# Attention phase reordered: the last two query projections run chunk by chunk, query scales are finished per chunk, and the sample attention moves behind the first five prompt blocks with deferred cache loads

A Trainium2 kernel in Tile, reviewed for correctness before it was run.

## The reference

~~~python
import math
import jax, jax.numpy as jnp
from jax import lax
import numpy as np
D_MODEL = 1024
BATCH = 1
SEQ = 1024
DEPTH = 1
DEC_BATCH = 8
DEC_SEQ = 4
PAST_LEN = 2048
PAGE_SIZE = 128
HEAD_DIM = 64
MIX_WIDTH = D_MODEL
ATT_WIDTH = MIX_WIDTH // 2
CONV_DIM = MIX_WIDTH - ATT_WIDTH
N_Q_HEADS = ATT_WIDTH // HEAD_DIM
N_KV_HEADS = 2
GQA_GROUP = N_Q_HEADS // N_KV_HEADS
CONV_GROUPS = CONV_DIM // HEAD_DIM
CONV_WIDTH = 3
WINDOW = 128
BLOCK = 128
N_BUCKETS = 32
MAX_DISTANCE = 128
D_FF = 2816
D_PLE = 256
RMS_EPS = 1e-6
IN_COLS = ATT_WIDTH + 2 * N_KV_HEADS * HEAD_DIM + 3 * CONV_DIM
NEG_INF = -1e30
kernel_name = "hybrid_swa_shortconv_macaron_decoder_step"
def _rms(x, g):
    x32 = x.astype(jnp.float32)
    y = x32 * lax.rsqrt(jnp.mean(x32 * x32, axis=-1, keepdims=True) + RMS_EPS)
    return y.astype(x.dtype) * g
def _swiglu(h, w_gate, w_up, w_down):
    return (jax.nn.silu(h @ w_gate) * (h @ w_up)) @ w_down
def _rel_bucket(dist):
    max_exact = N_BUCKETS // 2
    d = jnp.maximum(dist, 0)
    df = jnp.maximum(d, 1).astype(jnp.float32)
    large = max_exact + (jnp.log(df / max_exact) / math.log(MAX_DISTANCE / max_exact)
                         * (N_BUCKETS - max_exact)).astype(jnp.int32)
    large = jnp.minimum(large, N_BUCKETS - 1)
    return jnp.where(d < max_exact, d, large)
def _rel_bias(table, dist):
    b = table[_rel_bucket(dist)]
    qn, kn = dist.shape
    return jnp.transpose(b, (2, 0, 1)).reshape(N_KV_HEADS, GQA_GROUP, qn, kn)
def _sink_attention(q, k, v, bias, mask, sinks):
    s = jnp.einsum('...qhgd,...khd->...hgqk', q, k).astype(jnp.float32) * (HEAD_DIM ** -0.5)
    s = jnp.where(mask, s + bias.astype(jnp.float32), NEG_INF)
    sink = sinks.astype(jnp.float32)[..., None, None]
    m = jnp.maximum(jnp.max(s, axis=-1, keepdims=True), sink)
    e = jnp.exp(s - m)
    w = e / (jnp.sum(e, axis=-1, keepdims=True) + jnp.exp(sink - m))
    return jnp.einsum('...hgqk,...khd->...qhgd', w.astype(v.dtype), v)
def _attn_prompt(q, k, v, table, sinks):
    B, T = q.shape[:2]
    nb = T // BLOCK
    qb = q.reshape(B, nb, BLOCK, N_KV_HEADS, GQA_GROUP, HEAD_DIM)
    kb = k.reshape(B, nb, BLOCK, N_KV_HEADS, HEAD_DIM)
    vb = v.reshape(B, nb, BLOCK, N_KV_HEADS, HEAD_DIM)
    pad = jnp.zeros_like(kb[:, :1])
    kc = jnp.concatenate([jnp.concatenate([pad, kb[:, :-1]], axis=1), kb], axis=2)
    vc = jnp.concatenate([jnp.concatenate([pad, vb[:, :-1]], axis=1), vb], axis=2)
    qi = jnp.arange(BLOCK)[:, None]
    kj = jnp.arange(2 * BLOCK)[None, :]
    dist = qi + BLOCK - kj
    valid_key = (jnp.arange(nb)[:, None, None] * BLOCK - BLOCK + kj[None]) >= 0
    mask = (dist >= 0)[None] & (dist < WINDOW)[None] & valid_key
    bias = _rel_bias(table, dist)
    o = _sink_attention(qb, kc, vc, bias, mask[None, :, None, None], sinks)
    return o.reshape(B, T, ATT_WIDTH)
def _attn_sample(q, k_new, v_new, k_cache, v_cache, table, sinks):
    Bd, S = q.shape[:2]
    W = k_cache.shape[1]
    kc = jnp.concatenate([k_cache, k_new], axis=1)
    vc = jnp.concatenate([v_cache, v_new], axis=1)
    dist = jnp.arange(S)[:, None] + W - jnp.arange(W + S)[None, :]
    mask = (dist >= 0) & (dist < WINDOW)
    bias = _rel_bias(table, dist)
    qg = q.reshape(Bd, S, N_KV_HEADS, GQA_GROUP, HEAD_DIM)
    o = _sink_attention(qg, kc, vc, bias, mask, sinks)
    return o.reshape(Bd, S, ATT_WIDTH), kc[:, -W:], vc[:, -W:]
def _short_conv(u, buf, w_conv):
    T = u.shape[1]
    full = jnp.concatenate([buf, u], axis=1)
    y = w_conv[0] * full[:, 0:T]
    for j in range(1, CONV_WIDTH):
        y = y + w_conv[j] * full[:, j:j + T]
    return y, full[:, -(CONV_WIDTH - 1):]
def _layer(x, pe, lw, rel_bias, k_cache=None, v_cache=None, conv_buf=None):
    (g1, w1g, w1u, w1d, gm, w_in, qn, kn, sinks, w_conv, w_out,
     g2, w2g, w2u, w2d, gp, wpg, wpp) = lw
    B, T, _ = x.shape
    x = x + 0.5 * _swiglu(_rms(x, g1), w1g, w1u, w1d)
    z = _rms(x, gm) @ w_in
    o1 = ATT_WIDTH
    o2 = o1 + N_KV_HEADS * HEAD_DIM
    o3 = o2 + N_KV_HEADS * HEAD_DIM
    o4 = o3 + CONV_DIM
    o5 = o4 + CONV_DIM
    q = _rms(z[..., :o1].reshape(B, T, N_Q_HEADS, HEAD_DIM), qn)
    k = _rms(z[..., o1:o2].reshape(B, T, N_KV_HEADS, HEAD_DIM), kn)
    v = z[..., o2:o3].reshape(B, T, N_KV_HEADS, HEAD_DIM)
    gate_b = z[..., o3:o4]
    gate_c = z[..., o4:o5]
    h = z[..., o5:]
    sinks_g = sinks.reshape(N_KV_HEADS, GQA_GROUP)
    if k_cache is None:
        att = _attn_prompt(q, k, v, rel_bias, sinks_g)
        w = min(WINDOW, T)
        k_state, v_state = k[:, T - w:], v[:, T - w:]
        conv_buf = jnp.zeros((B, CONV_WIDTH - 1, CONV_DIM), x.dtype)
    else:
        att, k_state, v_state = _attn_sample(q, k, v, k_cache, v_cache, rel_bias, sinks_g)
    cv, conv_state = _short_conv(gate_c * h, conv_buf, w_conv)
    x = x + jnp.concatenate([att, gate_b * cv], axis=-1) @ w_out
    x = x + 0.5 * _swiglu(_rms(x, g2), w2g, w2u, w2d)
    x = x + jax.nn.sigmoid(_rms(x, gp) @ wpg) * (pe @ wpp)
    return x, k_state, v_state, conv_state
def setup_inputs(seed: int = 0) -> dict:
    key = jax.random.key(seed)
    ks = jax.random.split(key, 32)
    f32 = jnp.float32
    def nrm(k, shape, scale):
        return jax.random.normal(k, shape, f32) * scale
    def gain(k, shape):
        return 1.0 + 0.05 * jax.random.normal(k, shape, f32)
    win = min(WINDOW, PAST_LEN)
    D = D_MODEL
    return {
        "x_prompt": nrm(ks[0], (BATCH, SEQ, D), 1.0),
        "x_sample": nrm(ks[1], (DEC_BATCH, DEC_SEQ, D), 1.0),
        "p_prompt": nrm(ks[2], (DEPTH, BATCH, SEQ, D_PLE), 1.0),
        "p_sample": nrm(ks[3], (DEPTH, DEC_BATCH, DEC_SEQ, D_PLE), 1.0),
        "cache_k": nrm(ks[4], (DEPTH, DEC_BATCH, win, N_KV_HEADS, HEAD_DIM), 1.0),
        "cache_v": nrm(ks[5], (DEPTH, DEC_BATCH, win, N_KV_HEADS, HEAD_DIM), 1.0),
        "state_conv": nrm(ks[6], (DEPTH, DEC_BATCH, CONV_WIDTH - 1, CONV_DIM), 1.0),
        "rel_bias": nrm(ks[7], (N_BUCKETS, N_Q_HEADS), 0.5),
        "g_ffn1": gain(ks[8], (DEPTH, D)),
        "w1_gate": nrm(ks[9], (DEPTH, D, D_FF), D ** -0.5),
        "w1_up": nrm(ks[10], (DEPTH, D, D_FF), D ** -0.5),
        "w1_down": nrm(ks[11], (DEPTH, D_FF, D), D_FF ** -0.5),
        "g_mix": gain(ks[12], (DEPTH, D)),
        "w_in": nrm(ks[13], (DEPTH, D, IN_COLS), D ** -0.5),
        "q_norm": gain(ks[14], (DEPTH, HEAD_DIM)),
        "k_norm": gain(ks[15], (DEPTH, HEAD_DIM)),
        "sinks": nrm(ks[16], (DEPTH, N_Q_HEADS), 1.0),
        "w_conv": nrm(ks[17], (DEPTH, CONV_WIDTH, CONV_DIM), CONV_WIDTH ** -0.5),
        "w_out": nrm(ks[18], (DEPTH, MIX_WIDTH, D), MIX_WIDTH ** -0.5),
        "g_ffn2": gain(ks[19], (DEPTH, D)),
        "w2_gate": nrm(ks[20], (DEPTH, D, D_FF), D ** -0.5),
        "w2_up": nrm(ks[21], (DEPTH, D, D_FF), D ** -0.5),
        "w2_down": nrm(ks[22], (DEPTH, D_FF, D), D_FF ** -0.5),
        "g_ple": gain(ks[23], (DEPTH, D)),
        "w_ple_gate": nrm(ks[24], (DEPTH, D, D), D ** -0.5),
        "w_ple_proj": nrm(ks[25], (DEPTH, D_PLE, D), D_PLE ** -0.5),
    }
def reference(x_prompt, x_sample, p_prompt, p_sample, cache_k, cache_v, state_conv, rel_bias,
              g_ffn1, w1_gate, w1_up, w1_down, g_mix, w_in, q_norm, k_norm, sinks, w_conv, w_out,
              g_ffn2, w2_gate, w2_up, w2_down, g_ple, w_ple_gate, w_ple_proj):
    xp, xs = x_prompt, x_sample
    kp_l, vp_l, cp_l, ks_l, vs_l, cs_l = [], [], [], [], [], []
    for i in range(DEPTH):
        lw = (g_ffn1[i], w1_gate[i], w1_up[i], w1_down[i], g_mix[i], w_in[i], q_norm[i], k_norm[i],
              sinks[i], w_conv[i], w_out[i], g_ffn2[i], w2_gate[i], w2_up[i], w2_down[i],
              g_ple[i], w_ple_gate[i], w_ple_proj[i])
        xp, kp, vp, cp = _layer(xp, p_prompt[i], lw, rel_bias)
        xs, ksn, vsn, csn = _layer(xs, p_sample[i], lw, rel_bias,
                                   k_cache=cache_k[i], v_cache=cache_v[i], conv_buf=state_conv[i])
        kp_l.append(kp); vp_l.append(vp); cp_l.append(cp)
        ks_l.append(ksn); vs_l.append(vsn); cs_l.append(csn)
    k_win_prompt = jnp.stack(kp_l)
    v_win_prompt = jnp.stack(vp_l)
    conv_prompt = jnp.stack(cp_l)
    k_win_sample = jnp.stack(ks_l)
    v_win_sample = jnp.stack(vs_l)
    conv_sample = jnp.stack(cs_l)
    return (xp, xs, k_win_prompt, v_win_prompt, conv_prompt, k_win_sample, v_win_sample, conv_sample)
_drawn_inputs = setup_inputs
def setup_inputs(seed=0):
    import zlib
    import numpy as np
    out = dict(_drawn_inputs(seed))
    spreads = {}
    factors = {'q_norm': 8.0, 'sinks': 8.0, 'g_ffn2': 3.669, 'g_ple': 7.761}
    for name, (base, spread) in spreads.items():
        noise = np.random.default_rng([zlib.crc32(name.encode()), seed]).standard_normal(out[name].shape)
        drawn = base * np.exp(spread * noise) if base else spread * noise
        out[name] = __import__('jax').numpy.asarray(drawn.astype(out[name].dtype))
    for name, factor in factors.items():
        out[name] = (out[name] * factor).astype(out[name].dtype)
    return out
~~~

## The kernel before

This version passed the check below.

Parts that the change does not touch are left out, as marked.

~~~python
from contextlib import ExitStack
import concourse.bass as bass
import concourse.tile as tile
from concourse import mybir
from concourse._compat import with_exitstack
F32 = mybir.dt.float32
F32R = mybir.dt.float32r
I32 = mybir.dt.int32
AF = mybir.ActivationFunctionType
ALU = mybir.AluOpType
AX = mybir.AxisListType
P = 128
D = 1024
KT = 8
SEQ = 1024
NS = 32
NT = 1056
NB = 8
FF = 22
EPS = 1e-6
NEG = -1e30
CS = [0, 384, 768]
CW = [384, 384, 288]
CT = [3, 3, 3]
HC = 528
HH = 264
LEAD = 3
TBL = 383
PITCH = 8 * TBL
G1, GM, G2, GP = 0, 8, 16, 24
WC = 32
GQ, GK = 44, 45
SK, SKS = 46, 54
BD = 56
BO = 64
NVEC = 66
HALF = [slice(0, 64), slice(64, 128)]
ARENA = 49152
OPAT = [
# ... lines 40 to 42 left out
WAT = {5: 31680, 4: 32704, 6: 33728, 7: 34752, 1: 37888, 2: 38912, 3: 39936}
WS = 40960
WRAW = 43008
GAT, NG = 46080, 5
THAT = 48720
PAIRS = 11
UNITS = (1, 2, 3, 5, 6, 7, 4)
PAIRAT = [
# ... lines 51 to 55 left out
DWAT = {5: 31680, 4: 32704, 6: 33728, 7: 34752, 1: 37888, 2: 38656, 3: 39424}
DWS = 40960
DRAW = 42496
W0AT = 7920
FRAG = [1056 * k + 528 for k in (0, 4, 1, 5, 2, 6, 3)]
LASTAT = 40192
FLUSH = [
# ... lines 63 to 65 left out
RES = {4: (2, 0), 7: (1, 0), 8: (2, 1), 9: (3, 0), 10: (0, 0), 11: (1, 1), 12: (3, 1), 13: (0, 1)}
KORD = (1, 5, 2, 6, 3, 7, 0, 4)
XNAT = [
# ... lines 69 to 72 left out
UAT = [40512, 14848, 31680, 33728]
URAW = [42560, 43584]
URAW2 = [6144, 7168]
MIXAT = [0, 3072, 42560]
SLOT = [21504 + 1056 * i for i in range(9)] + [46720, 47776]
# ... lines 78 to 82 left out
):
    nc = tc.nc
    PS = bass.MemoryType.PSUM
    const = ctx.enter_context(tc.tile_pool(name="const", bufs=1))
    work = ctx.enter_context(tc.tile_pool(name="work", bufs=2))
    small = ctx.enter_context(tc.tile_pool(name="small", bufs=2))
    dram = ctx.enter_context(tc.tile_pool(name="dram", bufs=1, space=bass.MemoryType.DRAM))
    mm = ctx.enter_context(tc.tile_pool(name="mm", bufs=5, space=PS))
    sm = ctx.enter_context(tc.tile_pool(name="sm", bufs=3, space=PS))
# ... lines 92 to 100 left out
    X = [xr[:, k] for k in range(KT)]
# ... lines 102 to 107 left out
    def wtile(name, shape=None, dt=F32):
        return work.tile(shape or [P, HC], dt, name=name, tag="wk", bufs=6)
    def psb(pool=None):
        return (pool or mm).tile([P, 512], F32, name="ps", tag="ps")
# ... lines 112 to 114 left out
    flags = set()
    def after(d, fn):
        queue.append((now[0] + d, seq[0], fn))
        seq[0] += 1
    def run_first():
        queue.sort(key=lambda q: q[:2])
        queue.pop(0)[2]()
    def need(flag):
        while flag not in flags:
            run_first()
    RAW, HL = 2, 4
# ... lines 126 to 151 left out
    def wget(i):
# ... lines 153 to 155 left out
        return parts[i]
    def wdone(i):
        assert i == st["done"], (i, st)
        parts.pop(i)
        st["done"] += 1
    def tick(split=True):
        now[0] += 1
        if split and can_split():
# ... lines 164 to 172 left out
    UNIT = {}
# ... lines 174 to 181 left out
    xs_d = dram.tile([P, KT, NT], F32, name="xs_d")
    xm_d = dram.tile([P, KT, NT], F32, name="xm_d")
    hd = dram.tile([6, P, NT], F32, name="hd")
    hop = dram.tile([PAIRS, 7, P, NT], F32, name="hop")
    pp_d = dram.tile([P, KT, NT], F32, name="pp_d")
    vec = const.tile([P, NVEC], F32, name="vec")
    ident = const.tile([P, P], F32, name="ident")
    ones = const.tile([P, 1], F32, name="ones")
# ... lines 190 to 213 left out
    def small_chain(ms, y, n):
        rsqrt_chain((ms, y, small.tile([P, n], F32, name="nt", tag=f"nt{n}", bufs=1 if n > 6 else 2)))
# ... lines 216 to 219 left out
    def square(c, k):
        W = CW[c]
# ... lines 222 to 228 left out
    def xn_tiles(c):
        W = CW[c]
# ... lines 231 to 242 left out
    def norm_r(c, name, s):
        W = CW[c]
        r = small.tile([P, 3], F32, name="pr", tag=f"pr{c}", bufs=1)
        def sums():
            p2 = psb(sm)
            ms = small.tile([P, 3], F32, name="pms", tag="pms")
# ... lines 249 to 270 left out
    def proj(u, c):
        wh, wl = wget(u)
        ps = psb()
        W = CW[c]
# ... lines 275 to 277 left out
    OPS = (1, 5, 2, 6, 7, 3, 4)
# ... lines 279 to 518 left out
    def n_stat(c):
        acc = nacc[c]
        p2 = psb(sm)
        ms = small.tile([P, 2, 3], F32, name="nms", tag="nms")
        r = small.tile([P, 2, 3], F32, name="nr", tag="nr")
# ... lines 524 to 705 left out
    class Down:
# ... lines 707 to 710 left out
        def load(self, pr, *ops):
            for o in ops:
                nc.gpsimd.dma_start(out=unit(pr, o), in_=hop[pr, UNITS.index(o)])
        def residual(self, m, c):
            t = wtile("res")
            s = slice(c * HC, (c + 1) * HC)
            nc.sync.dma_start(out=t, in_=self.src[:, m, s])
            return lambda: nc.gpsimd.tensor_tensor(out=X[m][:, s], in0=X[m][:, s], in1=t, op=ALU.add)
        def first(self, q):
            ld = self.load
# ... lines 721 to 725 left out
        def run(self, prev):
# ... lines 727 to 732 left out
            for i, f in enumerate(FLUSH):
                nxt = None
                for c in range(2):
                    if c and i + 1 < len(FLUSH):
                        nxt = self.w[i + 1]
                        nxt.sums()
                    done = (lambda r=f[0], c=c: self.hook(r, c)) if last_row[f[0]] == i and f[0] else None
                    q = DownQuad(w, c, f, done)
                    if c:
# ... lines 742 to 745 left out
                        for pr in range(f[1], f[2]):
                            if last_use[pr] == i and pr + 4 < PAIRS:
                                for o in UNITS:
                                    q.then.setdefault(o, []).append(lambda pr=pr, o=o: self.load(pr + 4, o))
                    if i in (4, 5) and c:
                        src = from_hd(10, i - 4)
                    if i in (5, 6) and c == 0:
                        hops.extend(hop_last(10, i - 5, src))
                    if i == len(FLUSH) - 1 and c:
                        q.then[2] = [split_one]
                    if c == 0:
# ... lines 757 to 761 left out
                    prev = q
                    if c and i + 2 < len(FLUSH):
                        self.w[i + 2] = self.weights(i + 2)
                    if (i, c) in ((len(FLUSH) - 2, 1), (len(FLUSH) - 1, 0)):
                        st["end"] = self.end - 3 * c
                        pump_dma()
                w = nxt
            segment(None, prev)
            self.hook(0, 0)
            split_one()
            self.hook(0, 1)
    tb_d = dram.tile([8, TBL], F32, name="tb_d")
    rep_d = dram.tile([P, PITCH], F32, name="rep_d")
    bs_d = dram.tile([P, 2, 132], F32, name="bs_d")
    def bias_table():
        tb = const.tile([33, 8], F32, name="tb")
        oh = wtile("oh", shape=[33, TBL])
        nc.gpsimd.dma_start(out=tb, in_=table)
        nc.gpsimd.dma_start(out=oh, in_=onehot)
        ps = psb(sm)
        nc.tensor.matmul(ps[:8, :TBL], lhsT=tb, rhs=oh, start=True, stop=True)
        t = wtile("tbv", shape=[8, TBL])
        nc.vector.tensor_copy(out=t, in_=ps[:8, :TBL])
        nc.gpsimd.dma_start(out=tb_d, in_=t)
        flat = tb_d.rearrange("h m -> (h m)")
        nc.gpsimd.dma_start(out=rep_d, in_=flat.unsqueeze(0).broadcast_to([P, PITCH]))
    pv = peT.rearrange("p (k t) -> p k t", k=2)
    PL = 14784
# ... lines 790 to 796 left out
    def pe_load(raw, src, s):
        for k in range(2):
            nc.sync.dma_start(out=raw[k][:, s], in_=src(k)[:, s])
    def pe_split(raw, hi, lo, s):
        for k in range(2):
# ... lines 802 to 804 left out
    def pe_group(m, c):
        o = pout[pn[0] % 4]
        pn[0] += 1
        for h in range(2):
# ... lines 809 to 817 left out
            else:
                nc.vector.tensor_copy(out=o[:, h * HH:(h + 1) * HH], in_=ps[:, :HH])
        nc.sync.dma_start(out=pp_d[:, m, c * HC:(c + 1) * HC], in_=o)
    wsrc = lambda k: wpp[k]
    psrc = lambda k: pv[:, k]
# ... lines 823 to 826 left out
    for k in range(KT):
        (nc.scalar if k % 2 else nc.sync).dma_start(out=chunk(k, 0), in_=xin[:, k, 0:HC])
    pe_load(praw, psrc, t1_)
    pe_load(qraw, wsrc, s1)
# ... lines 831 to 842 left out
    for k in range(KT):
        nc.sync.dma_start(out=chunk(k, 1), in_=xin[:, k, HC:NT])
    for m in range(4):
        pe_group(m, 1)
# ... lines 847 to 854 left out
    def norm_hook(g, xm):
        def hook(r, ch):
# ... lines 857 to 859 left out
            for c in ((0,), (1, 2))[ch]:
                for m in (r, r + 4):
                    square(c, m)
            if ch and xm:
                for m in (r, r + 4):
                    nc.sync.dma_start(out=xm_d[:, m], in_=X[m])
        return hook
    def first_units(U, name, g, evac):
# ... lines 868 to 871 left out
        def group(u, c):
            ps = proj(U + u, c)
            if c == 2:
                wdone(U + u)
            tick(c == 2)
            return ps
        a = group(0, 0)
# ... lines 879 to 902 left out
    dp = Down(w1d, xin, norm_hook(GM, True), 4)
    dp.run(gate_up(w1gu, G1, lw1, chunk1_steps(G1), dp))
    mix = [at("mix", MIXAT[c], KT * CW[c]).rearrange("p (k w) -> p k w", k=KT) for c in range(3)]
    U0 = UNIT["win"]
    ks = [slot(0, [P, 1056], F32R, "ks0"), slot(10, [P, 1056], F32R, "ks1")]
    kend = at("kend", 31520, 160)
    vtm = slot(1, [P, 8, P], F32, "vtm")
    vsm = at("vsm", 44864, P, rows=NS)
    bias = [slot(2 + kv, [P, 4, 256], F32, f"bias{kv}") for kv in range(2)]
    kct = slot(6, [P, 8, P], F32, "kct")
    vct = slot(8, [P, 8, P], F32, "vct")
    misc = at("misc", 31008, 512)
    bs = misc[:, 0:264].rearrange("p (k w) -> p k w", k=2)
    qs = misc[:, 264:392].rearrange("p (i t) -> p i t", t=NS)
    bn = misc[:, 392:456].rearrange("p (k b t) -> p k b t", k=2, t=4)
    sst = at("sst", 14592, 64).rearrange("p (i b s) -> p i b s", i=4, b=8)
    rep_f = rep_d.rearrange("q m -> (q m)")
    rows = rep_f[127:127 + 127 * (PITCH - 1)].rearrange("(q r) -> q r", r=PITCH - 1)
    lastrow = rep_f[127 + 127 * (PITCH - 1):]
    for h in range(8):
        o = h * TBL
        nc.gpsimd.dma_start(out=bias[h // 4][:127, h % 4], in_=rows[:, o:o + 256])
        nc.gpsimd.dma_start(out=bias[h // 4][127:128, h % 4], in_=lastrow[o:o + 256].unsqueeze(0))
        nc.gpsimd.dma_start(
            out=bs_d[(h % 4) * NS:(h % 4 + 1) * NS, h // 4].rearrange("(b t) k -> b t k", t=4),
            in_=rows[0:4, o:o + 132].unsqueeze(0).broadcast_to([8, 4, 132]),
        )
    nc.gpsimd.dma_start(out=bs, in_=bs_d)
    nc.gpsimd.dma_start(out=kct, in_=kcT.rearrange("p (b w) -> p b w", b=8))
    nc.gpsimd.dma_start(out=vct, in_=vc.rearrange("p (b w) -> p b w", b=8))
    nc.sync.dma_start(out=sst, in_=stT.rearrange("p (i b s) -> p i b s", i=4, b=8))
    nc.sync.dma_start(out=kwsT[:, :, 0:124], in_=kct[:, :, 4:128])
    nc.sync.dma_start(out=vws.rearrange("b w c -> w b c")[0:124], in_=vct[4:128])
    bo = vec[:, BO:BO + 2]
    def k_evac(c, ps):
        W = CW[c]
        kg = wtile("kg")
        sq = wtile("ksq")
        nc.vector.tensor_tensor(out=kg[:, :W], in0=ps[:, :W], in1=rbc("nm", c), op=ALU.mult)
        nc.scalar.activation(out=sq[:, :W], in_=kg[:, :W], func=AF.Square)
        def stat():
            p2 = psb(sm)
            ms = small.tile([P, 3, 2], F32, name="kms", tag="kms")
            r = small.tile([P, 3, 2], F32, name="kr", tag="kr")
            nc.vector.memset(ms, 1.0)
            for i, o, n in tiles_of(c):
                nc.tensor.matmul(p2[:n, 2 * i:2 * i + 2], lhsT=sq[:, o:o + n], rhs=bo, start=True, stop=True)
            nf = 3 if c < 2 else 2
            nc.vector.tensor_scalar(out=ms[:, :nf], in0=p2[:, :2 * nf].rearrange("p (i h) -> p i h", h=2), scalar1=1.0 / 64, scalar2=EPS, op0=ALU.mult, op1=ALU.add)
            if nf < 3:
                nc.vector.tensor_scalar(out=ms[:NS, 2], in0=p2[:NS, 4:6], scalar1=1.0 / 64, scalar2=EPS, op0=ALU.mult, op1=ALU.add)
            small_chain(ms.rearrange("p i h -> p (i h)"), r.rearrange("p i h -> p (i h)"), 6)
            def bc():
                p3 = psb(sm)
                for i, o, n in tiles_of(c):
                    for kv in range(2):
                        nc.tensor.matmul(p3[kv * 64:(kv + 1) * 64, o:o + n], lhsT=r[:n, i, kv:kv + 1].broadcast_to([n, 64]), rhs=ident[:n, :n], start=True, stop=True)
                nc.vector.scalar_tensor_tensor(out=kg[:, :W], in0=kg[:, :W], scalar=vec[:, GK:GK + 1], in1=p3[:, :W], op0=ALU.mult, op1=ALU.mult)
                sl = slice(CS[c], CS[c] + W)
                for kv in range(2):
                    own, other = HALF[kv], HALF[1 - kv]
                    nc.scalar.copy(out=ks[kv][own, sl], in_=kg[own, :W])
                    nc.vector.tensor_tensor(out=ks[kv][other, sl], in0=kg[own, :W], in1=ks[kv][own, sl].bitcast(F32), op=ALU.subtract)
                flags.add(("k", c))
                if c == 2:
                    nc.scalar.copy(out=kend, in_=kg[:, 128:288])
                    nc.sync.dma_start(out=kwpT, in_=kend[:, 0:P])
                    nc.sync.dma_start(out=kwsT[:, :, 124:128], in_=kend[:, P:].rearrange("p (b s) -> p b s", s=4))
            after(2, bc)
        after(2, stat)
    def v_evac(c, ps):
        W = CW[c]
        vT = wtile("vT")
        nc.vector.tensor_tensor(out=vT[:, :W], in0=ps[:, :W], in1=rbc("nm", c), op=ALU.mult)
        def tr():
# ... lines 978 to 981 left out
            nc.scalar.copy(out=vtm[:, 3 * c:3 * c + nf], in_=p2[:, :nf * P].rearrange("p (i d) -> p i d", d=P))
            flags.add(("v", c))
            if c == 2:
                nc.scalar.copy(out=vsm, in_=p2[:NS, 256:384])
                nc.sync.dma_start(out=vwp, in_=vtm[:, 7])
                for b in range(8):
                    nc.sync.dma_start(out=vws[b, 124:128], in_=vsm[4 * b:4 * b + 4])
        after(2, tr)
    msq = at("msq", 14656, 72).rearrange("p (t i h) -> p t i h", t=9, i=4)
    rq = at("rq", 14728, 72).rearrange("p (t i h) -> p t i h", t=9, i=4)
    nc.vector.memset(msq, 1.0)
    def q_evac(i, c, ps):
        W = CW[c]
        sq = wtile("qsq")
        z = wtile("qz")
        nc.vector.tensor_tensor(out=z[:, :W], in0=ps[:, :W], in1=rbc("nm", c), op=ALU.mult)
        nc.scalar.activation(out=sq[:, :W], in_=z[:, :W], func=AF.Square)
        nc.scalar.activation(out=mix[c][:, i], in_=z[:, :W], func=AF.Identity, scale=vec[:, GQ:GQ + 1])
        def stat():
            p2 = psb(sm)
            for t, o, n in tiles_of(c):
                nc.tensor.matmul(p2[:n, 2 * t:2 * t + 2], lhsT=sq[:, o:o + n], rhs=bo, start=True, stop=True)
            nf = 3 if c < 2 else 2
            nc.vector.tensor_scalar(out=msq[:, 3 * c:3 * c + nf, i], in0=p2[:, :2 * nf].rearrange("p (t h) -> p t h", h=2), scalar1=1.0 / 64, scalar2=EPS, op0=ALU.mult, op1=ALU.add)
            if nf < 3:
                nc.vector.tensor_scalar(out=msq[:NS, 8, i], in0=p2[:NS, 4:6], scalar1=1.0 / 64, scalar2=EPS, op0=ALU.mult, op1=ALU.add)
            flags.add(("q", i, c))
            if i == 3 and c == 2:
                rqf = rq.rearrange("p t i h -> p (t i h)")
                small_chain(msq.rearrange("p t i h -> p (t i h)"), rqf, 72)
                nc.vector.tensor_scalar(out=rqf, in0=rqf, scalar1=0.125, scalar2=None, op0=ALU.mult)
                after(1, q_sample)
        after(2, stat)
    def q_sample():
        p2 = psb(sm)
        for i in range(4):
            for kv in range(2):
                nc.tensor.matmul(p2[kv * 64:(kv + 1) * 64, i * NS:(i + 1) * NS], lhsT=rq[:NS, 8, i, kv:kv + 1].broadcast_to([NS, 64]), rhs=ident[:NS, :NS], start=True, stop=True)
        nc.vector.tensor_tensor(out=qs, in0=mix[2][:, 0:4, 256:288], in1=p2[:, :P].rearrange("p (i t) -> p i t", t=NS), op=ALU.mult)
        for kv in range(2):
            nc.vector.tensor_tensor(
                out=bn[:, kv], in0=bs[:, kv, 128:132].unsqueeze(1).broadcast_to([P, 8, 4]),
                in1=vec[:, BD:BD + 8].unsqueeze(2).broadcast_to([P, 8, 4]), op=ALU.add,
            )
        flags.add("qs")
    tasks = []
    def block_tasks(b):
        c, qo = b // 3, (b % 3) * P
        k0 = (b - 1) * P if b else 0
        kw = 256 if b else P
        bo_ = 256 - kw
        S, PT, cell = [None, None], [None, None], {}
        def split():
            qh = slot(8, [P, 4, 2, P], F32R, "qh")
            ql = at("ql", 31008, 512, F32R).rearrange("p (i q) -> p i q", i=4)
            cell["q"] = qh, ql
            for kv in range(2):
                own, other = HALF[kv], HALF[1 - kv]
                q = mix[c][own, :, qo:qo + P][:, 0:4]
                nc.scalar.copy(out=qh[own, :, kv], in_=q)
                nc.scalar.copy(out=qh[other, :, kv], in_=q)
                nc.vector.tensor_tensor(out=ql[own], in0=q, in1=qh[own, :, kv].bitcast(F32), op=ALU.subtract)
        def scores(half):
            pss = [psb(sm), psb(sm)]
            qh, ql = cell["q"]
            keys = slice(k0, k0 + kw)
            for ii in range(2):
                i = 2 * half + ii
                for kv in range(2):
                    out = pss[kv][:, ii * 256:ii * 256 + kw]
                    nc.tensor.matmul(out, lhsT=qh[:, i, kv], rhs=ks[kv][:, keys], start=True, stop=False)
                for kv in range(2):
                    out = pss[kv][:, ii * 256:ii * 256 + kw]
                    nc.tensor.matmul(out, lhsT=ql[HALF[kv], i], rhs=ks[kv][HALF[kv], keys], start=False, stop=True)
            for kv in range(2):
                if half == 0:
                    S[kv] = slot(4 + kv, [P, 4, 256], F32, "S")
                s = S[kv]
                for ii in range(2):
                    i = 2 * half + ii
                    nc.vector.scalar_tensor_tensor(out=s[:, i, :kw], in0=pss[kv][:, ii * 256:ii * 256 + kw], scalar=rq[:, b, i, kv:kv + 1], in1=bias[kv][:, i, bo_:], op0=ALU.mult, op1=ALU.add)
                if half == 1:
                    softmax(kv)
        def softmax(kv):
            s = S[kv]
            mx = small.tile([P, 4], F32, name="mx", tag="mx")
# ... lines 1068 to 1070 left out
            dm = small.tile([P, 4], F32, name="dm", tag="dm")
            nm = small.tile([P, 4], F32, name="nm", tag="nm")
            den = small.tile([P, 4], F32, name="den", tag="den")
            nc.vector.tensor_tensor(out=dm, in0=sk, in1=mx, op=ALU.subtract)
            nc.vector.tensor_scalar(out=nm, in0=mx, scalar1=-1.0, scalar2=None, op0=ALU.mult)
            nc.scalar.activation(out=dm, in_=dm, func=AF.Exp)
            for i in range(4):
                nc.scalar.activation(out=s[:, i, :kw], in_=s[:, i, :kw], func=AF.Exp, bias=nm[:, i:i + 1], accum_out=den[:, i:i + 1])
            nc.vector.tensor_tensor(out=den, in0=den, in1=dm, op=ALU.add)
            nc.vector.reciprocal(out=den, in_=den)
            nc.gpsimd.tensor_tensor(out=s[:, :, :kw], in0=s[:, :, :kw], in1=den.unsqueeze(2).broadcast_to([P, 4, kw]), op=ALU.mult)
        def trans(kv):
            pt = slot(6 + kv, [P, 2, 512], F32, "PT")
            PT[kv] = pt
            for kt in range(kw // P):
# ... lines 1086 to 1088 left out
                (nc.scalar.copy if kt else nc.vector.tensor_copy)(out=pt[:, kt], in_=ps)
        def av():
            ps = psb(sm)
            nk = kw // P
# ... lines 1093 to 1096 left out
            nc.scalar.copy(out=mix[c][:, 0:4, qo:qo + P], in_=ps.rearrange("p (i q) -> p i q", q=P))
            flags.add(("att", b))
        return [(0, split), (1, lambda: scores(0)), (2, lambda: scores(1)), (3, lambda: trans(0)), (4, lambda: trans(1)), (7, av)]
    def sample_tasks():
        S, PT = [None, None], [None, None]
        def scores(kv):
            need("qs")
            r_ = slice(kv * 64, kv * 64 + 64)
            s = slot(4 + kv, [P, 8, 132], F32, "Ss")
            S[kv] = s
            lhs = qs[r_].rearrange("p i t -> p (i t)")
            for half in range(2):
                ps = psb(sm)
                nc.tensor.matmul(ps, lhsT=lhs, rhs=kct[r_, 4 * half:4 * half + 4].rearrange("p b w -> p (b w)"), start=True, stop=True)
                for b in range(4 * half, 4 * half + 4):
                    nc.vector.scalar_tensor_tensor(out=s[:, b, :P], in0=ps[:, (b % 4) * P:(b % 4 + 1) * P], scalar=vec[:, BD + b:BD + b + 1], in1=bs[:, kv, :P], op0=ALU.add, op1=ALU.add)
            ps = psb(sm)
            nc.tensor.matmul(ps[:, :NS], lhsT=lhs, rhs=kend[r_, P:], start=True, stop=True)
            nc.vector.tensor_tensor(out=s[:, :, P:], in0=ps[:, :NS].rearrange("p (b t) -> p b t", t=4), in1=bn[:, kv], op=ALU.add)
            mx = small.tile([P, 1], F32, name="smx", tag="smx")
            dm = small.tile([P, 1], F32, name="sdm", tag="sdm")
            nm = small.tile([P, 1], F32, name="snm", tag="snm")
            den = small.tile([P, 1], F32, name="sden", tag="sden")
# ... lines 1120 to 1123 left out
            nc.vector.tensor_tensor(out=dm, in0=sk, in1=mx, op=ALU.subtract)
            nc.vector.tensor_scalar(out=nm, in0=mx, scalar1=-1.0, scalar2=None, op0=ALU.mult)
            nc.scalar.activation(out=dm, in_=dm, func=AF.Exp)
            nc.scalar.activation(out=sf, in_=sf, func=AF.Exp, bias=nm, accum_out=den)
            nc.vector.tensor_tensor(out=den, in0=den, in1=dm, op=ALU.add)
            nc.vector.reciprocal(out=den, in_=den)
            nc.vector.tensor_scalar(out=sf, in0=sf, scalar1=den, scalar2=None, op0=ALU.mult)
        def trans(kv):
            pt = slot(6 + kv, [P, 8, P], F32, "PTs")
            ptn = wtile("ptn", shape=[NS, P])
            PT[kv] = (pt, ptn)
            for half in range(2):
                ps = psb(sm)
                for b in range(4):
                    nc.tensor.transpose(out=ps[:, b * P:(b + 1) * P], in_=S[kv][:, 4 * half + b, :P], identity=ident)
                (nc.scalar.copy if half else nc.vector.tensor_copy)(out=pt[:, 4 * half:4 * half + 4], in_=ps.rearrange("p (b q) -> p b q", q=P))
            new = wtile("pnew", shape=[P, 8, 4])
            nc.vector.tensor_copy(out=new, in_=S[kv][:, :, P:])
            ps = psb(sm)
            nc.tensor.transpose(out=ps[:NS, :P], in_=new.rearrange("p b t -> p (b t)"), identity=ident)
            nc.vector.tensor_copy(out=ptn, in_=ps[:NS, :P])
        def av():
            ps = psb(sm)
            both = [slice(kv * 64, kv * 64 + 64) for kv in range(2)]
            for b in range(8):
                for kv, r_ in enumerate(both):
                    nc.tensor.matmul(ps[r_, :P], lhsT=vct[:, b, r_], rhs=PT[kv][0][:, b], start=(b == 0), stop=False)
            for kv, r_ in enumerate(both):
                nc.tensor.matmul(ps[r_, :P], lhsT=vsm[:, r_], rhs=PT[kv][1], start=False, stop=True)
            nc.scalar.copy(out=mix[2][:, 0:4, 256:288], in_=ps[:, :P].rearrange("p (i t) -> p i t", t=NS))
            flags.add(("att", 8))
        return [(0, lambda: scores(0)), (1, lambda: scores(1)), (5, lambda: trans(0)), (6, lambda: trans(1)), (8, av)]
    def later(lst, t0):
        for d, fn in lst:
            after(t0 + d, fn)
    def kvq_evac(u, c, ps):
        if u == 0:
            k_evac(c, ps)
        elif u == 1:
            v_evac(c, ps)
        else:
            q_evac(u - 2, c, ps)
        if u == 1 and c == 1:
            st["end"] = 26
    first_units(U0, "nm", GM, kvq_evac)
    for i in range(2, 4):
        for c in range(3):
            ps = proj(U0 + 2 + i, c)
            q_evac(i, c, ps)
            tick()
        wdone(U0 + 2 + i)
    in_order(False)
    t0 = 3
    order = ["s", 0, 1, 2, 3, 4, 5, 6, 7]
    PERIOD = 3
    sched = t0
    half_after = []
    att = []
    h0 = 2
    for b in order:
        lst = sample_tasks() if b == "s" else block_tasks(b)
        for d, fn in lst:
            att.append((h0 + d, len(att), fn))
        h0 += 4 if b != "s" else 9
    att.sort(key=lambda a: a[:2])
    hnow = [0]
    def half():
        hnow[0] += 1
        while att and att[0][0] <= hnow[0]:
            att.pop(0)[2]()
    def proj2(u, c):
        wh, wl = wget(u)
        ps = psb()
        W = CW[c]
        for k in range(KT):
            ks = slice(k * P, (k + 1) * P)
            nc.tensor.matmul(ps[:, :W], lhsT=wh[:, ks], rhs=xnh[c][k], start=(k == 0), stop=False)
            nc.tensor.matmul(ps[:, :W], lhsT=wl[:, ks], rhs=xnh[c][k], start=False, stop=False)
            nc.tensor.matmul(ps[:, :W], lhsT=wh[:, ks], rhs=xnl[c][k], start=False, stop=(k == KT - 1))
            if k == 3:
                half()
        return ps
    def split_mix(c):
        W = CW[c]
        xn_tiles(c)
        def one(k0):
            for k in range(k0, k0 + 2):
                nc.scalar.copy(out=xnh[c][k], in_=mix[c][:, k])
                nc.vector.tensor_tensor(out=xnl[c][k], in0=mix[c][:, k], in1=xnh[c][k].bitcast(F32), op=ALU.subtract)
            if k0 + 2 < KT:
                after(1, lambda: one(k0 + 2))
            else:
                flags.add(("mx", c))
        def begin():
            for b in [3 * c, 3 * c + 1, 3 * c + 2]:
                while ("att", b) not in flags:
                    att.pop(0)[2]()
            one(0)
        after(1, begin)
    ucol = at("ucol", 35776, 72).rearrange("p (i n) -> p i n", i=4)
    for i in range(4):
        uc, uh, ub = (U0 + 6 + 3 * i + n for n in range(3))
        w = [vec[:, WC + 3 * i + n:WC + 3 * i + n + 1] for n in range(3)]
        carry = None
        for c in range(3):
            W = CW[c]
            ps = proj2(uc, c)
            if c == 2:
                wdone(uc)
            cg = wtile("cg")
            rb = rbc("nm", c)
            nc.vector.tensor_tensor(out=cg[:, :W], in0=ps[:, :W], in1=rb, op=ALU.mult)
            nc.gpsimd.tensor_tensor(out=cg[:, :W], in0=cg[:, :W], in1=rb, op=ALU.mult)
            tick(); half()
            ps = proj2(uh, c)
            if c == 2:
                wdone(uh)
            u = wtile("u")
            y = wtile("cy")
            n = min(W, SEQ - CS[c])
            if c == 0:
                nc.gpsimd.memset(u[:, 0:2], 0.0)
            else:
                nc.gpsimd.tensor_copy(out=u[:, 0:2], in_=carry[:, 384:386])
            nc.vector.tensor_tensor(out=u[:, 2:2 + n], in0=ps[:, :n], in1=cg[:, :n], op=ALU.mult)
            nc.vector.tensor_scalar(out=y[:, :n], in0=u[:, 0:n], scalar1=w[0], scalar2=None, op0=ALU.mult)
            nc.vector.scalar_tensor_tensor(out=y[:, :n], in0=u[:, 1:1 + n], scalar=w[1], in1=y[:, :n], op0=ALU.mult, op1=ALU.add)
            nc.vector.scalar_tensor_tensor(out=y[:, :n], in0=u[:, 2:2 + n], scalar=w[2], in1=y[:, :n], op0=ALU.mult, op1=ALU.add)
            if c == 2:
                us = small.tile([P, 8, 6], F32, name="us", tag="us", bufs=1)
                ys = y[:, n:W].rearrange("p (b t) -> p b t", t=4)
                nc.gpsimd.tensor_copy(out=us[:, :, 0:2], in_=sst[:, i])
                nc.vector.tensor_tensor(out=us[:, :, 2:6], in0=ps[:, n:W].rearrange("p (b t) -> p b t", t=4), in1=cg[:, n:W].rearrange("p (b t) -> p b t", t=4), op=ALU.mult)
                nc.vector.tensor_scalar(out=ys, in0=us[:, :, 0:4], scalar1=w[0], scalar2=None, op0=ALU.mult)
                nc.vector.scalar_tensor_tensor(out=ys, in0=us[:, :, 1:5], scalar=w[1], in1=ys, op0=ALU.mult, op1=ALU.add)
                nc.vector.scalar_tensor_tensor(out=ys, in0=us[:, :, 2:6], scalar=w[2], in1=ys, op0=ALU.mult, op1=ALU.add)
                nc.gpsimd.tensor_copy(out=ucol[:, i, 0:2], in_=u[:, n:n + 2])
                nc.gpsimd.tensor_copy(out=ucol[:, i, 2:18].rearrange("p (b s) -> p b s", s=2), in_=us[:, :, 4:6])
            nc.gpsimd.tensor_tensor(out=y[:, :W], in0=y[:, :W], in1=rb, op=ALU.mult)
            carry = u
            tick(); half()
            ps = proj2(ub, c)
            if c == 2:
                wdone(ub)
            nc.vector.tensor_tensor(out=mix[c][:, 4 + i], in0=y[:, :W], in1=ps[:, :W], op=ALU.mult)
            tick(); half()
            if i == 3:
                split_mix(c)
    nc.sync.dma_start(out=cvp, in_=ucol[:, :, 0:2])
    nc.sync.dma_start(out=cvs, in_=ucol[:, :, 2:18])
    def load_xm(ks):
        for k in ks:
            nc.sync.dma_start(out=X[k], in_=xm_d[:, k])
    UO = UNIT["wout"]
    def out_group(m, c):
        need(("mx", c))
        ps = proj(UO + m, c)
        x = X[m][:, cols(c)]
        nc.vector.tensor_tensor(out=x, in0=x, in1=ps[:, :CW[c]], op=ALU.add)
    need(("mx", 0))
    need(("mx", 1))
    load_xm(range(5))
    steps0 = chunk0_steps(G2)
    lw2 = None
    order = [(m, c) for m0 in (0, 4) for c in (0, 1) for m in range(m0, m0 + 4)] + [(m, 2) for m in range(KT)]
    for m, c in order:
        if (m, c) == (0, 1):
            while st["split"] < 26:
# ... lines 1292 to 1294 left out
        if c == 2:
            wdone(UO + m)
        tick()
        if c == 1:
            n_square(0, m)
            nc.sync.dma_start(out=xs_d[:, m, 0:HC], in_=X[m][:, 0:HC])
        if c == 2:
            n_square(1, m)
            nc.sync.dma_start(out=xs_d[:, m, HC:NT], in_=X[m][:, HC:NT])
            if steps0:
                steps0.pop(0)()
# ... lines 1306 to 1311 left out
    UG = UNIT["wpg"]
    pgate, pproj = {}, {}
    def ple_proj(m):
        pproj[m] = at("pp", SLOT[m % 6], NT)
        nc.sync.dma_start(out=pproj[m], in_=pp_d[:, m])
    def ple_gate(m, c):
        pgate[m, c] = proj(UG + m, c)
        tick()
    def ple(m, c):
        W = CW[c]
# ... lines 1322 to 1328 left out
        nc.vector.scalar_tensor_tensor(out=x, in0=t[:, :W], scalar=0.5, in1=x, op0=ALU.mult, op1=ALU.add)
        nc.sync.dma_start(out=yT[:, m * NT + CS[c]:m * NT + CS[c] + W], in_=x)
    ple_proj(0)
    def gate_evac(m, c, ps):
        pgate[m, c] = ps
        if c == 0 and m < 3:
            ple_proj(m + 1)
        if m == 3 and c == 0:
            st["end"] = 34
        ple(m, c)
# ... lines 1339 to 1342 left out
    for m in range(4, 8):
        if m + 2 < 8:
            ple_proj(m + 2)
        for c in range(3):
            ple_gate(m, c)
            if c == 2:
                wdone(UG + m)
            ple(m, c)
    drain()
def _onehot():
# ... lines 1353 to 1359 left out
    b = np.where((d >= 0) & (d < 128), b, 32)
    return (np.arange(33)[:, None] == b[None]).astype(np.float32)
def _cols(w):
    n = w.shape[1] // P
    return w.reshape(8, P, n, P).transpose(2, 1, 0, 3).reshape(n, P, 1024)
def kernel(**inputs):
# ... lines 1366 to 1380 left out
    vec[:, GQ] = np.tile(a["q_norm"][0], 2)
    vec[:, GK] = np.tile(a["k_norm"][0], 2)
    vec[:, SK:SK + 8] = a["sinks"][0][None]
    vec[:, SKS:SKS + 2] = np.repeat(a["sinks"][0].reshape(2, 4).T, NS, axis=0)
    row = np.arange(P)
    vec[:, BD:BD + 8] = np.where((row[:, None] // 4) % 8 == np.arange(8)[None], 0.0, NEG)
    vec[:, BO:BO + 2] = row[:, None] // 64 == np.arange(2)[None]
    arrays["vecs"] = vec
    arrays["ident"] = np.eye(P, dtype=f)
# ... lines 1390 to 1400 left out
    heads = [np.concatenate([w[:, i * 64:(i + 1) * 64], w[:, (i + 4) * 64:(i + 5) * 64]], axis=1) for i in range(4)]
    order = [w[:, 512:640], w[:, 640:768], *heads]
    for i in range(4):
        order += [w[:, o + i * P:o + (i + 1) * P] for o in (1280, 1792, 768)]
    arrays["win"] = _cols(np.concatenate(order, axis=1))
    w = a["w_out"][0]
    rows = [w[h * 64:(h + 1) * 64] for i in range(4) for h in (i, i + 4)] + [w[512:]]
# ... lines 1408 to 1411 left out
    arrays["wpg"] = _cols(a["w_ple_gate"][0])
    arrays["kcT"] = a["cache_k"][0].reshape(NB, P, P).transpose(2, 0, 1).reshape(P, NB * P)
    arrays["vc"] = a["cache_v"][0].reshape(NB, P, P).transpose(1, 0, 2).reshape(P, NB * P)
    arrays["stT"] = a["state_conv"][0].reshape(NB, 2, 4, P).transpose(3, 2, 0, 1).reshape(P, 64)
    arrays = {f"in_{k}_dram": np.ascontiguousarray(v) for k, v in arrays.items()}
    nc = _bacc.Bacc("TRN2", target_bir_lowering=False, num_devices=1)
    args = [nc.dram_tensor(n, v.shape, F32, kind="ExternalInput").ap() for n, v in arrays.items()]
    outs = [(P, KT * (SEQ + NS)), (P, P), (P, P), (P, 4, 2), (P, NB, P), (NB, P, P), (P, 4, 16)]
    args += [nc.dram_tensor(f"out_{i}_dram", s, F32, kind="ExternalOutput").ap() for i, s in enumerate(outs)]
    with tile.TileContext(nc, schedule_with_timeline_sim=True) as tc:
        tile_decoder_layer(tc, *args)
    res = _run(nc, [arrays], core_ids=[0]).results[0]
    yT, kwpT, vwp, cvp, kwsT, vws, cvs = (np.asarray(res[f"out_{i}_dram"]) for i in range(len(outs)))
    y = yT.reshape(P, KT, NT).transpose(2, 1, 0).reshape(NT, D)
    return (
# ... lines 1427 to 1436 left out
~~~

## The change

The change starts prompt attention earlier. The last two query units are projected chunk by chunk, and each chunk's `rq` is finished on its own, so block 0 can run inside the remaining query projections. The sample step moves between blocks 4 and 5. Its cache and bias loads become `cache_load`, issued on the sync queue once the shared slots are free. Results are meant to stay the same; only the order of work and the issuing queue of three loads change.

~~~diff
--- before.py
+++ after.py
@@ -926,14 +926,15 @@
         nc.gpsimd.dma_start(
             out=bs_d[(h % 4) * NS:(h % 4 + 1) * NS, h // 4].rearrange("(b t) k -> b t k", t=4),
             in_=rows[0:4, o:o + 132].unsqueeze(0).broadcast_to([8, 4, 132]),
         )
-    nc.gpsimd.dma_start(out=bs, in_=bs_d)
-    nc.gpsimd.dma_start(out=kct, in_=kcT.rearrange("p (b w) -> p b w", b=8))
-    nc.gpsimd.dma_start(out=vct, in_=vc.rearrange("p (b w) -> p b w", b=8))
     nc.sync.dma_start(out=sst, in_=stT.rearrange("p (i b s) -> p i b s", i=4, b=8))
-    nc.sync.dma_start(out=kwsT[:, :, 0:124], in_=kct[:, :, 4:128])
-    nc.sync.dma_start(out=vws.rearrange("b w c -> w b c")[0:124], in_=vct[4:128])
+    def cache_load():
+        nc.sync.dma_start(out=bs, in_=bs_d)
+        nc.sync.dma_start(out=kct, in_=kcT.rearrange("p (b w) -> p b w", b=8))
+        nc.sync.dma_start(out=vct, in_=vc.rearrange("p (b w) -> p b w", b=8))
+        nc.sync.dma_start(out=kwsT[:, :, 0:124], in_=kct[:, :, 4:128])
+        nc.sync.dma_start(out=vws.rearrange("b w c -> w b c")[0:124], in_=vct[4:128])
     bo = vec[:, BO:BO + 2]
     def k_evac(c, ps):
         W = CW[c]
         kg = wtile("kg")
@@ -1005,15 +1006,16 @@
             nc.vector.tensor_scalar(out=msq[:, 3 * c:3 * c + nf, i], in0=p2[:, :2 * nf].rearrange("p (t h) -> p t h", h=2), scalar1=1.0 / 64, scalar2=EPS, op0=ALU.mult, op1=ALU.add)
             if nf < 3:
                 nc.vector.tensor_scalar(out=msq[:NS, 8, i], in0=p2[:NS, 4:6], scalar1=1.0 / 64, scalar2=EPS, op0=ALU.mult, op1=ALU.add)
             flags.add(("q", i, c))
-            if i == 3 and c == 2:
-                rqf = rq.rearrange("p t i h -> p (t i h)")
-                small_chain(msq.rearrange("p t i h -> p (t i h)"), rqf, 72)
-                nc.vector.tensor_scalar(out=rqf, in0=rqf, scalar1=0.125, scalar2=None, op0=ALU.mult)
-                after(1, q_sample)
+            if i == 3:
+                flat = lambda t: t[:, 3 * c:3 * c + 3].rearrange("p t i h -> p (t i h)")
+                small_chain(flat(msq), flat(rq), 24)
+                nc.vector.tensor_scalar(out=flat(rq), in0=flat(rq), scalar1=0.125, scalar2=None, op0=ALU.mult)
+                flags.add(("rq", c))
         after(2, stat)
     def q_sample():
+        need(("rq", 2))
         p2 = psb(sm)
         for i in range(4):
             for kv in range(2):
                 nc.tensor.matmul(p2[kv * 64:(kv + 1) * 64, i * NS:(i + 1) * NS], lhsT=rq[:NS, 8, i, kv:kv + 1].broadcast_to([NS, 64]), rhs=ident[:NS, :NS], start=True, stop=True)
@@ -1031,8 +1033,9 @@
         kw = 256 if b else P
         bo_ = 256 - kw
         S, PT, cell = [None, None], [None, None], {}
         def split():
+            need(("rq", c))
             qh = slot(8, [P, 4, 2, P], F32R, "qh")
             ql = at("ql", 31008, 512, F32R).rearrange("p (i q) -> p i q", i=4)
             cell["q"] = qh, ql
             for kv in range(2):
@@ -1151,9 +1154,9 @@
             for kv, r_ in enumerate(both):
                 nc.tensor.matmul(ps[r_, :P], lhsT=vsm[:, r_], rhs=PT[kv][1], start=False, stop=True)
             nc.scalar.copy(out=mix[2][:, 0:4, 256:288], in_=ps[:, :P].rearrange("p (i t) -> p i t", t=NS))
             flags.add(("att", 8))
-        return [(0, lambda: scores(0)), (1, lambda: scores(1)), (5, lambda: trans(0)), (6, lambda: trans(1)), (8, av)]
+        return [(4, cache_load), (6, q_sample), (7, lambda: scores(0)), (8, lambda: scores(1)), (12, lambda: trans(0)), (13, lambda: trans(1)), (15, av)]
     def later(lst, t0):
         for d, fn in lst:
             after(t0 + d, fn)
     def kvq_evac(u, c, ps):
@@ -1165,27 +1168,17 @@
             q_evac(u - 2, c, ps)
         if u == 1 and c == 1:
             st["end"] = 26
     first_units(U0, "nm", GM, kvq_evac)
-    for i in range(2, 4):
-        for c in range(3):
-            ps = proj(U0 + 2 + i, c)
-            q_evac(i, c, ps)
-            tick()
-        wdone(U0 + 2 + i)
     in_order(False)
-    t0 = 3
-    order = ["s", 0, 1, 2, 3, 4, 5, 6, 7]
-    PERIOD = 3
-    sched = t0
-    half_after = []
+    order = [0, 1, 2, 3, 4, "s", 5, 6, 7]
     att = []
     h0 = 2
     for b in order:
         lst = sample_tasks() if b == "s" else block_tasks(b)
         for d, fn in lst:
             att.append((h0 + d, len(att), fn))
-        h0 += 4 if b != "s" else 9
+        h0 += 4 if b != "s" else 16
     att.sort(key=lambda a: a[:2])
     hnow = [0]
     def half():
         hnow[0] += 1
@@ -1202,8 +1195,17 @@
             nc.tensor.matmul(ps[:, :W], lhsT=wh[:, ks], rhs=xnl[c][k], start=False, stop=(k == KT - 1))
             if k == 3:
                 half()
         return ps
+    for c in range(3):
+        for i in range(2, 4):
+            ps = proj2(U0 + 2 + i, c) if c else proj(U0 + 2 + i, c)
+            if c == 2:
+                wdone(U0 + 2 + i)
+            q_evac(i, c, ps)
+            tick(c == 2)
+            if c:
+                half()
     def split_mix(c):
         W = CW[c]
         xn_tiles(c)
         def one(k0):
~~~

## The check

The check is the build for the chip, then a run in the instruction-level simulator with its race detector on. The run must end, and the outputs must be finite and agree with the reference within bounds. The ways it can end:

A. it passes
B. a data race: two accesses to the same memory (SBUF, PSUM or DRAM) that nothing orders, a PSUM bank conflict among them
C. a semaphore race: a wait that different increments can meet, or an increment or clear that is not ordered with a wait and can change what the wait sees
D. deadlock or hang: instructions wait on each other for ever, whether the build finds the cycle, the simulator stops, or the run times out
E. NaN or inf turns up in an output or on the way
F. wrong values: finite, but they differ from the reference by more than the check allows
G. a read of memory that was never written or still holds another tile's data, or an access out of bounds
H. the build refuses the kernel: no space, an operand or instruction that the hardware rules do not allow, or a check of the builder such as low-precision accumulation
I. the chip stops the program with an error

## The review, before the run

**Shared arena space (riskiest).** `kct` shares slot 6 with block `PT[0]`. `vct` shares slot 8 with `qh`. `misc` (`bs`, `qs`, `bn`) shares 31008..31520 with `ql`. The sample data used to be consumed before any block ran; now the blocks come first.

With `h0` starting at 2 and growing by 4, block 4 starts at 18. Its scores are at 19 and 20, its transposes at 21 and 22, and its `av` at 25. The sample has `h0` = 22:
- `cache_load` at 26
- `q_sample` at 28
- scores at 29 and 30
- transposes at 34 and 35
- `av` at 37

`h0 += 16` puts block 5's `split` at 38.

So `kct` is written after block 4's `av` has read `PT`. `vct` and `bs` are written after the last reads of `qh` and `ql`. Block 5 overwrites slot 8 and `misc` only after the sample `av`. Sample `PTs` overwrites `kct` at 34, after both score passes and after the `kwsT` store was traced. Ties sort by `len(att)`, so `av` of block b precedes `trans(0)` of block b+1, as before.

**Data that must live longer.**
- `kend` is 31520..31680, between `misc` and the unit buffer at 31680.
- `vsm` is 44864..44992, just past `mix[2]`, which ends at 44864.
- `rq` ends at 14800, below the unit buffer at 14848.
- The sample query columns `mix[2][:, 0:4, 256:288]` are overwritten only by the sample `av`.

No visible write in the convolution loop reaches these ranges.

**Per-chunk `rq`.** `flat` takes `t[:, 3 * c:3 * c + 3]`, which is 3·4·2 = 24 contiguous values, matching `small_chain(..., 24)`. The three chunks cover t = 0..8 once, so each value gets 0.125 once. Row 8 beyond `NS` holds the memset 1.0. Stats for i = 0..2 of a chunk are queued earlier than i = 3, so `msq` is complete. Tag `nt24` has one buffer, used and released inside each chain.

**Flags.** `q_evac(3, 0)` queues its stat two ticks ahead. The second tick comes just before half-step 2, where block 0's `split` asks for `("rq", 0)`. Chunk 1 is ready before block 3 at 14, and chunk 2 before `q_sample` at 28. `q_sample` sets `"qs"` before the sample scores, and `bn` reads `bs` after its load.

**Half-steps.** The query loop contributes 8 and the convolution loop 6 per chunk. The last task, at 53, falls in convolution chunk index 7, before `split_mix` at i = 3.

**Weight units.** Units 4 and 5 are now held together, while there are four hi/lo places (`HL` = 4). Units 0..3 are done by then, so both fit beside units 6 and 7. `wdone` is called as 4 then 5, which satisfies its assertion. The body of `wget` is hidden; this relies on it splitting on demand or on the four earlier `tick(c == 2)` calls.

**Pool slots.** In tag `wk`, each `sq` lives two ticks, so the query loop stays under six. The sample transposes fall at 34 and 35, after `cg` and inside the `uh` projection. At most the carried `u`, `cg`, two `ptn` and one `pnew` are live, which is five. After that, `u` and `y` fit as the old carry is released. Tag `sm` never exceeds its three banks, because scores evacuate both of theirs before returning. Program order is feasible, so turning `in_order` off earlier cannot create a cycle by itself.

**DMA.** The three loads have no cast and are legal on sync. `bs_d` is a tracked DRAM tile. The load-then-store on `kct` and `vct` is an ordinary tracked dependence. The sync queue may stall behind block 4, which costs time only.

**Uninitialised reads.** Block 0 now goes first, but its visible accesses use `:kw` and `kw // P`, and all of `qh` and `ql` is written.

**PSUM.** `half()` inside `proj2` uses other banks; start and stop flags are unchanged.

**Least trust:** the reuse of slots 6, 8 and `misc` around `cache_load`. The margin there is a single half-step, 25 against 26.

A 86%, B 2%, C 1%, D 3%, E 1%, F 3%, G 2%, H 2%, I 0%.

Forecast: A.

## The result

The version passed the check.

## An earlier try

An earlier version of this change read memory that it had not written, or went out of bounds:

~~~text
RuntimeError: Attempt to read data for sbuf tensor misc_a31008_9078 (id: 406) accessed memory that's potentially conflicting with
  - ql_a31008_9887 (line 98, id: 496)
~~~

From that version to this one:

~~~diff
--- before.py
+++ after.py
@@ -921,21 +921,21 @@
     lastrow = rep_f[127 + 127 * (PITCH - 1):]
     for h in range(8):
         o = h * TBL
         nc.gpsimd.dma_start(out=bias[h // 4][:127, h % 4], in_=rows[:, o:o + 256])
         nc.gpsimd.dma_start(out=bias[h // 4][127:128, h % 4], in_=lastrow[o:o + 256].unsqueeze(0))
         nc.gpsimd.dma_start(
             out=bs_d[(h % 4) * NS:(h % 4 + 1) * NS, h // 4].rearrange("(b t) k -> b t k", t=4),
             in_=rows[0:4, o:o + 132].unsqueeze(0).broadcast_to([8, 4, 132]),
         )
-    nc.gpsimd.dma_start(out=bs, in_=bs_d)
     nc.sync.dma_start(out=sst, in_=stT.rearrange("p (i b s) -> p i b s", i=4, b=8))
     def cache_load():
+        nc.sync.dma_start(out=bs, in_=bs_d)
         nc.sync.dma_start(out=kct, in_=kcT.rearrange("p (b w) -> p b w", b=8))
         nc.sync.dma_start(out=vct, in_=vc.rearrange("p (b w) -> p b w", b=8))
         nc.sync.dma_start(out=kwsT[:, :, 0:124], in_=kct[:, :, 4:128])
         nc.sync.dma_start(out=vws.rearrange("b w c -> w b c")[0:124], in_=vct[4:128])
     bo = vec[:, BO:BO + 2]
     def k_evac(c, ps):
         W = CW[c]
         kg = wtile("kg")
         sq = wtile("ksq")
@@ -1006,22 +1006,21 @@
             nc.vector.tensor_scalar(out=msq[:, 3 * c:3 * c + nf, i], in0=p2[:, :2 * nf].rearrange("p (t h) -> p t h", h=2), scalar1=1.0 / 64, scalar2=EPS, op0=ALU.mult, op1=ALU.add)
             if nf < 3:
                 nc.vector.tensor_scalar(out=msq[:NS, 8, i], in0=p2[:NS, 4:6], scalar1=1.0 / 64, scalar2=EPS, op0=ALU.mult, op1=ALU.add)
             flags.add(("q", i, c))
             if i == 3:
                 flat = lambda t: t[:, 3 * c:3 * c + 3].rearrange("p t i h -> p (t i h)")
                 small_chain(flat(msq), flat(rq), 24)
                 nc.vector.tensor_scalar(out=flat(rq), in0=flat(rq), scalar1=0.125, scalar2=None, op0=ALU.mult)
                 flags.add(("rq", c))
-                if c == 2:
-                    after(1, q_sample)
         after(2, stat)
     def q_sample():
+        need(("rq", 2))
         p2 = psb(sm)
         for i in range(4):
             for kv in range(2):
                 nc.tensor.matmul(p2[kv * 64:(kv + 1) * 64, i * NS:(i + 1) * NS], lhsT=rq[:NS, 8, i, kv:kv + 1].broadcast_to([NS, 64]), rhs=ident[:NS, :NS], start=True, stop=True)
         nc.vector.tensor_tensor(out=qs, in0=mix[2][:, 0:4, 256:288], in1=p2[:, :P].rearrange("p (i t) -> p i t", t=NS), op=ALU.mult)
         for kv in range(2):
             nc.vector.tensor_tensor(
                 out=bn[:, kv], in0=bs[:, kv, 128:132].unsqueeze(1).broadcast_to([P, 8, 4]),
                 in1=vec[:, BD:BD + 8].unsqueeze(2).broadcast_to([P, 8, 4]), op=ALU.add,
@@ -1150,19 +1149,19 @@
             ps = psb(sm)
             both = [slice(kv * 64, kv * 64 + 64) for kv in range(2)]
             for b in range(8):
                 for kv, r_ in enumerate(both):
                     nc.tensor.matmul(ps[r_, :P], lhsT=vct[:, b, r_], rhs=PT[kv][0][:, b], start=(b == 0), stop=False)
             for kv, r_ in enumerate(both):
                 nc.tensor.matmul(ps[r_, :P], lhsT=vsm[:, r_], rhs=PT[kv][1], start=False, stop=True)
             nc.scalar.copy(out=mix[2][:, 0:4, 256:288], in_=ps[:, :P].rearrange("p (i t) -> p i t", t=NS))
             flags.add(("att", 8))
-        return [(0, cache_load), (3, lambda: scores(0)), (4, lambda: scores(1)), (8, lambda: trans(0)), (9, lambda: trans(1)), (11, av)]
+        return [(4, cache_load), (6, q_sample), (7, lambda: scores(0)), (8, lambda: scores(1)), (12, lambda: trans(0)), (13, lambda: trans(1)), (15, av)]
     def later(lst, t0):
         for d, fn in lst:
             after(t0 + d, fn)
     def kvq_evac(u, c, ps):
         if u == 0:
             k_evac(c, ps)
         elif u == 1:
             v_evac(c, ps)
         else:
@@ -1172,19 +1171,19 @@
     first_units(U0, "nm", GM, kvq_evac)
     in_order(False)
     order = [0, 1, 2, 3, 4, "s", 5, 6, 7]
     att = []
     h0 = 2
     for b in order:
         lst = sample_tasks() if b == "s" else block_tasks(b)
         for d, fn in lst:
             att.append((h0 + d, len(att), fn))
-        h0 += 4 if b != "s" else 12
+        h0 += 4 if b != "s" else 16
     att.sort(key=lambda a: a[:2])
     hnow = [0]
     def half():
         hnow[0] += 1
         while att and att[0][0] <= hnow[0]:
             att.pop(0)[2]()
     def proj2(u, c):
         wh, wl = wget(u)
         ps = psb()
~~~

## Which parts matter

Each of these was run through the same check:

- the change without its part at lines 1009 to 1016 (from `if i == 3 and c == 2:`) of the kernel before: was refused by the build ("IndexError: pop from empty list /   line 1185, in half: att.pop(0)[2]() /   line 1036, in split: need(("rq", c))")
- the change without its part at lines 1035 to 1035 (from `qh = slot(8, [P, 4, 2, P], F32R, "qh")`) of the kernel before: passed the check

## Why

**Shared misc bytes.** `misc` and `ql` both start at 31008 and both span 512 columns, so each block's `split` overwrites `bs`, `qs` and `bn`. The earlier try still loaded `bs` once, before any block. It also queued `q_sample` by `after(1, q_sample)`, while block 0's `split` was already due at half-step 2.

That try stopped with a read of `misc` "potentially conflicting with" `ql`. By code order the likely first such read is `bs` in the `bn` sum of `q_sample`; the message does not name the instruction.

The final version rewrites all of `misc` that the sample reads, after block 4 has finished with `ql`. `cache_load` starts with `nc.sync.dma_start(out=bs, in_=bs_d)`, and `q_sample`, two half-steps later, writes `qs` and `bn`.

**The numbers.** Blocks 0 to 4 start at 2, 6, 10, 14 and 18.
- Block 4's scores, the last readers of `qh` and `ql`, come at 19 and 20. Its `av` comes at 25.
- The sample has `h0` = 22. `cache_load` is at 26, `q_sample` at 28, the scores at 29 and 30, the transposes at 34 and 35, and `av` at 37.
- `h0 += 4 if b != "s" else 16` puts block 5's `split` at 38.

So the sample owns slots 6 and 8 and `misc` from 26 to 37, with no block task inside that window.

**Slot 6.** `kct` and `PT[0]` share it. In the earlier try `cache_load` had offset 0, so it ran at 22, between block 4's `trans(0)` at 21 and its `av` at 25. By the code this would have put `kct` over `PT[0]` before `av` read it. The run stopped with the `misc` message, so this second collision is read from the code; not run alone. The final offset 4 clears it by one half-step. Inside the sample, `PTs` replaces `kct` at 34, after both score passes.

**Per-chunk scales.** `flat` cuts rows `3 * c` to `3 * c + 3`, which is 3·4·2 = 24 neighbouring values, and `small_chain` gets 24. The three chunks cover the nine rows once, so each value gets 0.125 once. A missed chunk would have left `rq` unwritten for its blocks; not run.

**Flags.** With the old `rq` code put back, the build stopped at `need(("rq", c))` in `split` with "IndexError: pop from empty list". Nothing added the flag, so `need` emptied the queue. The waiter must therefore not arrive without the code that sets its flag.

With only the `need` in `split` removed, the check passed, so the schedule alone is early enough. The stat of `q_evac(3, 0)` is due two ticks later. Those are the tick after that evacuation and the tick after `q_evac(2, 1)`. Only then does the half-step counter reach 2, and `rq` itself is first read by `scores(0)` at 3. That `need` is a guard, not the cause of the pass.

**Slots of tag wk.** A tight stretch is after the `uh` projection of the convolution trip i = 1, c = 1 (half-steps 33 to 38). The old carry, `cg`, two `ptn` and `u` make five. The carry's last read is the copy into `u[:, 0:2]`, and `y` is first written from `u` after that copy, so `y` can take the place of the carry and five of the six buffers are enough. The `ptn` pair is released by `av` at 37, inside the following `ub` projection.

**Not settled.** The bodies of `at`, `slot`, `wget` and `tick` are left out in whole or in part, so how the fixed-address tiles are tracked is known only through the result. Whether offset 4, the moved `bs` load and the later `q_sample` are each necessary was not run one by one. The `need(("rq", 2))` in `q_sample` was not run alone.

## On a chip

The Trainium skill's PSUM page says that two engines on one bank and quadrant at once raise an error and can return wrong data. The simulator pass shows no such conflict, and a run on a chip remains to confirm it for the newly interleaved attention and projection work. Whether the new order is faster is also open; nothing shown bears on it.

## The review in hindsight

The forecast was right. The deciding step was the half-step timetable for the shared arena: "`kct` is written after block 4's `av` has read `PT`. `vct` and `bs` are written after the last reads of `qh` and `ql`." It named slots 6, 8 and `misc` as the least trusted place, with "25 against 26". The earlier try failed in that area, on `misc` against `ql`, and its `cache_load` at 22 would have been on the wrong side of 25.

The flag paragraph is borne out too. It derived that the chunk-0 stat runs just before half-step 2, and the run without `need` in `split` passed, so that derivation stands without the guard.

The `wk` count agrees with the code as well. The review found five tiles live at the sample transposes and said that `u` and `y` fit "as the old carry is released". The old carry is last read by the copy that first writes `u`, and `y` is first written after that copy, so the six buffers suffice.

## What to carry to other kernels

When work that shares fixed addresses is reordered, list every tenant of each address with its first write and last read on one timeline, and check that each tenant writes its own data after the previous tenant's last read. A load issued early is lost as soon as another tenant's task moves in front of its reader, so the load, and whatever is computed from it into the same space, has to move behind that task or be given other space. When a wait flag is added, check that something already run or still queued sets it. Passing without the wait shows only that the present schedule is early enough.
